# Two-layer sequence model: convolution with attention, then retention, with modulated MLPs

A Trainium2 kernel in Tile, and a series of changes to it. Each change is traced through the code, then its result is given.

Activations live in `self.res`, and the projections of activations split their operands into a high and a low float32r half; `mm3` adds three matmuls per product in PSUM. Weights stream through five `raw` slots and are split by `make_unit` into `wh` and `wl` tiles with three slots each. `tail` ends a block and starts the next normalisation by leaving `acc`, `both` and a deferred `add_res` in `self.begun`; `norm_proj` then interleaves `modulated` calls, which write the halves in `h`, with `part` calls, which multiply them. Inside `manual_schedule` the named engines keep the order of the code, elsewhere the scheduler may reorder ready work, and Tile derives the waits that the data needs from the traced accesses.

## The inputs

The reference program's inputs, by name, type and shape:

~~~text
x: float32 [1, 256, 1024]
c: float32 [1, 1024]
ctx: float32 [1, 256, 1024]
c_ctx: float32 [1024]
ada_w: float32 [2, 1024, 6144]
ada_b: float32 [2, 6144]
norm_mix_g: float32 [2, 1024]
norm_mlp_g: float32 [2, 1024]
mlp_w1: float32 [2, 1024, 4096]
mlp_w2: float32 [2, 4096, 1024]
ev_w_in: float32 [1, 1024, 2304]
ev_w_out: float32 [1, 1024, 1024]
hy_conv_w: float32 [1, 3, 1536]
hy_conv_b: float32 [1, 1536]
hy_w1: float32 [1, 33, 64]
hy_b1: float32 [1, 64]
hy_w2: float32 [1, 64, 64]
hy_b2: float32 [1, 64]
hy_w3: float32 [1, 64, 1024]
hy_freq: float32 [1, 64]
hy_decay: float32 [1, 2, 512]
hy_bias: float32 [1, 512]
attn_sink: float32 [1, 8]
od_w_in: float32 [1, 1024, 8192]
od_w_out: float32 [1, 2048, 1024]
ret_log_rate: float32 [1, 2, 4]
final_g: float32 [1024]
~~~

## The kernel

This version passes the check below. Parts that the changes do not touch are left out, as marked.

~~~python
import math
from contextlib import nullcontext
import numpy as np
import concourse.bass as bass
import concourse.tile as tile
from concourse import mybir
F32 = mybir.dt.float32
F32R = mybir.dt.float32r
BF16 = mybir.dt.bfloat16
AF = mybir.ActivationFunctionType
ALU = mybir.AluOpType
AX = mybir.AxisListType
P = 128
D = 1024
KT = 8
SEQ = 256
TOK = 512
D_FF = 4096
EPS = 1e-6
GRID_W = 64
HY = 512
NFREQ = 256
NEG = -1e30
TWO_PI = 2.0 * math.pi
MAGIC = 1.5 * 2.0**23
RET_HEADS = 4
MLP1_TAGS = ((("qh", "ql"), ("kh0", "kl0")), (("kh1", "kl1"), ("vh", "vl")))
PRIO = 400
NORM_PRIO = 700
START_PRIO = 2000
T2_MLP, T2_EVEN, T2_ODD = 8, 8, 6
EVEN_MORE = 1
SINE2 = 1
W_AT = 3
SLOT0 = (2, 2, 2)
SLOTS = ((1, 1, 1, 1, 0, 2), (1, 1, 1, 1, 1, 1), (1, 1, 1, 1, 1, 1), (1, 0, 1, 0, 0, 0))
SPREAD2 = 2
SH_A, SC_A, G_A, SH_M, SC_M, G_M = range(6)
PAR = {}
_n = 0
for _name, _w in (
    ("cc", 16), ("mix_g0", 8), ("mix_g1", 8), ("mlp_g0", 8), ("mlp_g1", 8), ("fin_g", 8),
# ... lines 43 to 47 left out
N_PAR = _n
CST = {}
# ... lines 50 to 53 left out
N_CST = _n
def unit_list():
    u = []
    def a(name, kts, c0):
        u.append((name, tuple(kts), tuple(range(c0, c0 + 128))))
    def b(name, cols, js=range(4)):
        for j in js:
            u.append((name, (2 * j, 2 * j + 1), tuple(cols)))
    def mlp(layer):
        def w1(g):
            if g == 0:
                b(f"w1_{layer}", range(512))
            for m in range(4 if g == 0 else 0, 8):
                a(f"w1_{layer}", range(8), g * 1024 + m * 128)
        def w2(g):
            for m in range(8):
                a(f"w2_{layer}", range(8 * g, 8 * g + 8), m * 128)
        w1(0)
        for g in range(1, 4):
            w1(g)
            w2(g - 1)
        w2(3)
    iq, ik, iv = 1536, 2048, 2176
    def qcols(t):
        return [*range(iq + 64 * t, iq + 64 * t + 64), *range(iq + 64 * (4 + t), iq + 64 * (4 + t) + 64)]
    b("ev_in", [*range(ik, ik + 128), *range(iv, iv + 128), *qcols(0), *qcols(1)])
    for t in (2, 3):
        u.append(("ev_in", tuple(range(8)), tuple(qcols(t))))
    for i in range(4):
        a("ev_in", range(8), 512 + 128 * i)
        a("ev_in", range(8), 1024 + 128 * i)
    for i in range(4):
        a("ev_in", range(8), 128 * i)
    b("ev_out", range(512), (2, 3, 0, 1))
    for m in range(4, 8):
        a("ev_out", range(8), 128 * m)
    mlp(0)
    for hd in range(RET_HEADS):
        b("od_in", [*range(256 * hd, 256 * hd + 256), *range(1024 + 256 * hd, 1024 + 256 * hd + 256)])
        if 0 < hd < 3:
            od_out_units(u, hd - 1)
        for base in (2048, 4096, 6144):
            b("od_in", range(base + 512 * hd, base + 512 * hd + 512))
    od_out_units(u, 2)
    od_out_units(u, 3)
    mlp(1)
    return u
def od_out_units(u, hd):
    for mp in range(4):
        u.append(("od_out", tuple(range(4 * hd, 4 * hd + 4)), tuple(range(256 * mp, 256 * mp + 256))))
class Build:
    def __init__(self, tc, I, out, dbg=None):
        self.tc, self.nc, self.I, self.out, self.dbg = tc, tc.nc, I, out, dbg
        nc = self.nc
        self.V, self.S, self.G, self.PE = nc.vector, nc.scalar, nc.gpsimd, nc.tensor
        self.queue, self.los = [], []
        self.engines = {mybir.EngineType.PE, mybir.EngineType.Activation, mybir.EngineType.DVE}
        self.n_units = len(unit_list())
        self.unit_made = 0
    def dump(self, name, ap):
        if self.dbg is not None and name in self.dbg:
            self.nc.sync.dma_start(self.dbg[name], ap)
    def mm(self, o, lhsT, rhs, start, stop):
        return self.PE.matmul(o, lhsT=lhsT, rhs=rhs, start=start, stop=stop)
    def mm3(self, o, lhs, rhs, first, last):
        (lh, ll), (rh, rl) = lhs, rhs
        self.mm(o, lh, rh, first, False)
        self.mm(o, lh, rl, False, False)
        self.last_mm = self.mm(o, ll, rh, False, last).ins
    def tt(self, o, a, b, op, eng=None):
        return (eng or self.V).tensor_tensor(o, a, b, op=op)
    def lo(self, o, x, hi, eng=None):
        return self.tt(o, x, hi.bitcast(F32), ALU.subtract, eng)
    def psm(self):
        return self.ps.tile([P, 512], F32, tag="m", name="psm", bufs=3)
    def psa(self):
        return self.ps.tile([P, 512], F32, tag="a", name="psa", bufs=3)
    def four(self):
        return [self.psm(), self.psm(), self.psm(), self.psa()]
    def psd(self):
        return self.ps.tile([P, 512], F32, tag="d", name="psd", bufs=1)
    def psn(self):
        return self.ps.tile([P, 512], F32, tag="n", name="psn", bufs=1)
    def t2(self, n=512):
        return self.tmp2.tile([P, n], F32, tag="t2", name="t2", bufs=self.n_t2)
    def nq(self):
        return self.tmp.tile([P, 512], F32, tag="nq", name="nq", bufs=4)
    def raw(self, src):
        t = self.wp.tile([P, 1024], F32, tag="raw", name="raw", bufs=5)
        self.last_dma = self.nc.sync.dma_start(t, src).ins
        return t
    def unit_raw(self):
        src = self.raw(self.I["w"][self.unit_made])
        self.unit_made += 1
        return src
    def make_unit(self, src=None):
        with self.tc.high_priority(PRIO):
            src = src or self.unit_raw()
            hi = self.wp.tile([P, 1024], F32R, tag="wh", name="wh", bufs=3)
            lo = self.wp.tile([P, 1024], F32R, tag="wl", name="wl", bufs=3)
            self.S.copy(hi, src)
            self.lo(lo, src, hi)
        return hi, lo
    def make_ahead(self):
        if self.unit_made < self.n_units:
            self.queue.append(self.make_unit())
    def unit(self, ahead=2):
        while len(self.queue) < ahead and self.unit_made < self.n_units:
            self.queue.append(self.make_unit())
        return self.queue.pop(0)
    def ada_mm(self, ps, kt, j, n, rhs):
        self.PE.matmul(
            ps[32 * j : 32 * j + 32, 0:n], lhsT=self.csil[:, kt, :], rhs=rhs,
            start=kt == 0, stop=kt == 7, tile_position=(0, 32 * j),
        )
    def ada_out(self, layer, ps, n, runs):
        sb = self.tmp.tile([P, n], F32, tag="ad", name="ad", bufs=1)
# ... lines 171 to 176 left out
        src = ps2[:, 0:n].rearrange("p (b j x) -> p j b x", b=nb, j=4)
        for vec, kt, nk, f in runs:
            nj = nk // nb
            m = self.mod[layer][:, vec, kt : kt + nk]
            p0 = PAR[f"ada_b{layer}"][0] + 8 * vec + kt
            bias = self.par[:, p0 : p0 + nk].rearrange("p (j b) -> p j b", b=nb).unsqueeze(3).to_broadcast([P, nj, nb, 2])
            self.tt(m.rearrange("p (j b) i -> p j b i", b=nb), src[:, f // nb : f // nb + nj, :, 0:2], bias, ALU.add)
            if vec in (SC_A, SC_M):
                g0 = PAR[("mix_g" if vec == SC_A else "mlp_g") + str(layer)][0] + kt
                g = self.par[:, g0 : g0 + nk].unsqueeze(2).to_broadcast([P, nk, 2])
                self.V.scalar_tensor_tensor(m, m, 1.0, g, op0=ALU.add, op1=ALU.mult)
    def ada_first(self, fg):
        raws = []
        for c in range(4):
            raws.append(self.raw(self.I["ada0"][fg, c]))
            if c == W_AT:
                self.first_raw = self.unit_raw()
        self.last_load = self.last_dma
        ps = self.psd() if fg % 2 == 0 else self.psa()
        for c in range(4):
            for h in range(2):
                for j in range(4):
                    self.ada_mm(ps, 2 * c + h, j, P, raws[c][:, 512 * h + P * j : 512 * h + P * j + P])
            if c < 3:
                yield 1
        for _ in self.ada_out(0, ps, P, [(SH_A, 2 * fg, 2, 0), (SC_A, 2 * fg, 2, 2)]):
            yield 1
        yield 1
    def ada(self, layer, *vecs):
        ps = self.psd()
        n = 256 * len(vecs)
        for kt in range(KT):
            raws = [self.raw(self.I["ada"][layer, v, kt]) for v in vecs]
# ... lines 210 to 216 left out
    def ada_v(self, layer, vec, n):
        acc = [self.tmp2.tile([P, 1024], F32, tag="ac", name="ac", bufs=2) for _ in range(n)]
        for kt in range(KT):
            src = self.raw(self.I["ada"][layer, vec, kt])
            for i, a in enumerate(acc):
                c = self.csil[:, kt, i : i + 1]
                if kt:
# ... lines 224 to 228 left out
        for j in range(4):
            for i, a in enumerate(acc):
                self.PE.matmul(
                    ps[32 * j : 32 * j + 32, 0:256], lhsT=self.sel[:, i], rhs=a[:, 256 * j : 256 * j + 256],
                    start=i == 0, stop=i == n - 1, tile_position=(0, 32 * j),
                )
        for x in self.ada_out(layer, ps, 256, [(vec, 0, 8, 0)]):
            yield x
            yield x
    def more(self, n=1):
        for _ in range(n):
            while self.adas:
                try:
                    if next(self.adas[0]):
                        return
                    break
                except StopIteration:
                    self.adas.pop(0)
    def all_adas(self):
        while self.adas:
            self.more()
    def square(self, kt, g):
        sq = self.nq()
        self.S.activation(sq[:, g], self.res[:, kt, g], AF.Square)
        return sq
    def sums(self, T, n):
        acc = self.nq()
        g = slice(0, T)
        first = self.square(0, g)
        for kt in range(1, n):
            sq = self.square(kt, g)
            self.tt(acc[:, g], (first if kt == 1 else acc)[:, g], sq[:, g], ALU.add)
        return acc
    def rstd(self, acc, n, g, psr):
        rs = self.rstd_first(acc, n, g)
        self.across(rs, (g.stop - g.start) // P, psr[:, g], self.nq())
        return psr[:, g]
    def rstd_first(self, acc, n, g):
        return self.inv_sqrt(self.rstd_sums(self.rstd_parts(acc, n, g), g), (g.stop - g.start) // P, D)
    def rstd_parts(self, acc, n, g):
        for kt in range(n, KT - 1):
            sq = self.square(kt, g)
            self.tt(acc[:, g], acc[:, g], sq[:, g], ALU.add)
        return [acc] + ([self.square(KT - 1, g)] if n < KT else [])
    def rstd_sums(self, parts, g, ps=None):
        nt = (g.stop - g.start) // P
        ps = self.psa() if ps is None else ps
        for i, x in enumerate(parts):
            for t in range(nt):
                ts = slice(g.start + t * P, g.start + t * P + P)
                self.mm(ps[:, 2 * t : 2 * t + 2], x[:, ts], self.ones[:, 0:2], i == 0 and t == 0, i == len(parts) - 1 and t == nt - 1)
        return ps[:, 0 : 2 * nt].rearrange("p (t x) -> p t x", x=2)[:, :, 0]
    def across(self, rs, n, ps, dg):
        self.mm(ps, self.ones, self.diagonal(rs, n, dg), True, True)
    def diagonal(self, rs, n, dg):
        dg = dg[:, : n * P]
        self.tt(
            dg.rearrange("p (t j) -> p t j", t=n),
            self.ident.unsqueeze(1).to_broadcast([P, n, P]),
            rs.unsqueeze(2).to_broadcast([P, n, P]), ALU.mult,
        )
        return dg
    def inv_sqrt(self, x, n, count, eps=EPS):
        V = self.V
        v, r, a = (self.small.tile([P, 4], F32, tag=f"nw{i}", name="nw")[:, :n] for i in range(3))
        self.S.activation(r, x, AF.Sqrt, bias=self.eps if eps else 0.0, scale=1.0 / count)
        V.tensor_scalar(v, x, 1.0 / count, eps, op0=ALU.mult, op1=ALU.add)
        V.reciprocal(r, r)
        V.scalar_tensor_tensor(a, r, -0.5, r, op0=ALU.mult, op1=ALU.mult)
        self.tt(a, a, v, ALU.mult)
        V.scalar_tensor_tensor(r, a, 1.5, r, op0=ALU.add, op1=ALU.mult)
        return r
    def modulated(self, layer, sh, sc, psr, h, kts, g, new):
        mod = self.mod[layer]
        parts = []
        for kt in kts:
            t = new()
            for i in range(2):
                s = slice(max(g.start, SEQ * i), min(g.stop, SEQ * i + SEQ))
                if s.start < s.stop:
                    parts.append((kt, t, s, mod[:, sc, kt, i : i + 1], mod[:, sh, kt, i : i + 1]))
        for kt, t, s, a, b in parts:
            r = psr[:, s.start - g.start : s.stop - g.start]
            self.V.scalar_tensor_tensor(t[:, s], self.res[:, kt, s], a, r, op0=ALU.mult, op1=ALU.mult)
            self.last_act = self.S.activation(h[kt][0][:, s], t[:, s], AF.Identity, bias=b).ins
            self.los.append((h[kt], t, s, b))
            self.lows(2)
    def lows(self, lag=0):
        while len(self.los) > lag:
            h, t, s, b = self.los.pop(0)
            self.last_lo = self.V.scalar_tensor_tensor(h[1][:, s], t[:, s], b, h[0][:, s].bitcast(F32), op0=ALU.add, op1=ALU.subtract).ins
    def norm_late(self, layer, sh, sc, h, part):
        lat = slice(0, SEQ)
        mod = self.mod[layer]
        dg = self.nq()
        self.V.memset(dg[:, SEQ : SEQ + 2], 1.0 / P)
        for i, (hi, lo) in enumerate(self.h_whole):
            x, y = (z.rearrange("p (k t) -> p k t", k=4)[:, :, SEQ:] for z in (hi, lo))
            shift = mod[:, sh, 4 * i : 4 * i + 4, :]
            self.S.copy(x, shift)
            self.lo(y, shift, x)
        with self.tc.high_priority(NORM_PRIO):
            for kt in range(KT):
                r, c = self.res[:, kt, lat], mod[:, sc, kt, 0:1]
                self.S.activation(h[kt][0][:, lat], r, AF.Copy, scale=c)
                self.V.scalar_tensor_tensor(h[kt][1][:, lat], r, c, h[kt][0][:, lat].bitcast(F32), op0=ALU.mult, op1=ALU.subtract)
        acc = self.sums(SEQ, 6)
        with self.tc.manual_schedule(engines={mybir.EngineType.PE}):
            for j in range(3):
                part(j, None, (0, 1))
            sums = self.rstd_sums(self.rstd_parts(acc, 6, lat), lat, self.psd())
            part(3, None, (0, 1))
            with self.tc.high_priority(NORM_PRIO):
                self.diagonal(self.inv_sqrt(sums, 2, D), 2, dg)
            ps = self.psn()
            self.mm(ps[:, : SEQ + 2], self.ones, dg[:, : SEQ + 2], True, True)
            self.rms = self.tmp2.tile([P, SEQ + 2], F32, tag="diff", name="rms", bufs=1)
            with self.tc.high_priority(NORM_PRIO):
                self.S.copy(self.rms, ps[:, : SEQ + 2])
    def norm_proj(self, layer, sh, sc, h, part):
        lat, ctx = slice(0, SEQ), slice(SEQ, TOK)
        acc, both, late = self.begun
        prio = lambda: self.tc.high_priority(NORM_PRIO)
        def mod(g, *kts, flush=False):
            with prio():
                self.modulated(layer, sh, sc, both if g is lat else other, h, kts, g, self.nq if flush else self.t2)
                if flush:
                    self.lows()
        with self.tc.manual_schedule(engines=self.engines):
            mod(lat, 0, 1, flush=True)
            late()
            part(0, lat, (0,))
            with prio():
                sums = self.rstd_sums(self.rstd_parts(acc, 6, ctx), ctx)
            part(0, lat, (1,))
            mod(lat, 2, 3, flush=True)
            with prio():
                dg = self.diagonal(self.inv_sqrt(sums, 2, D), 2, self.nq())
            self.make_ahead()
            part(1, lat, (0,))
            mod(lat, 4, 5, flush=True)
            with prio():
                other = self.psa()[:, ctx]
                self.mm(other, self.ones, dg, True, True)
            part(1, lat, (1,))
            mod(ctx, 0, 1)
            part(2, lat, (0, 1))
            mod(ctx, 2, 3)
            part(0, ctx, (0, 1))
            mod(ctx, 4, 5)
            part(1, ctx, (0, 1))
            mod(lat, 6, 7)
            part(2, ctx, (0, 1))
            with prio():
                self.lows()
            self.make_ahead()
            mod(ctx, 6, 7, flush=True)
            part(3, lat, (0, 1))
            self.make_ahead()
            part(3, ctx, (0, 1))
    def split(self, pool, tag, src, n):
        hi = pool.tile([P, n], F32R, tag=tag, name="hi")
        lo = pool.tile([P, n], F32R, tag=tag, name="lo")
        self.S.copy(hi, src)
        self.lo(lo, src, hi)
        return hi, lo
    def add_res(self, ps, layer, vec, m, g):
        for i in range(2):
            s = slice(max(g.start, SEQ * i), min(g.stop, SEQ * i + SEQ))
            if s.start < s.stop:
                r = self.res[:, m, s]
                self.V.scalar_tensor_tensor(r, ps[:, s], self.mod[layer][:, vec, m, i : i + 1], r, op0=ALU.mult, op1=ALU.add)
    def split_part(self, h, pss):
        us = {}
        def part(j, g, xs):
            if j not in us:
                us[j] = self.unit(1)
            wh, wl = us[j]
            for x in xs:
                kt = 2 * j + x
                for m in range(4):
                    c = x * 512 + m * 128
                    g = g or slice(0, SEQ + 2)
                    self.mm3(
                        pss[m][:, g], (wh[:, c : c + 128], wl[:, c : c + 128]), (h[kt][0][:, g], h[kt][1][:, g]),
                        kt == 0 and g.start == 0, kt == 7 and (g.stop == TOK or self.T == SEQ),
                    )
        return part
    def proj_k(self, h, pss, kts, first, last, u=None, x0=0, ms=range(4)):
        wh, wl = u or self.unit()
        for x, kt in enumerate(kts):
            for m in ms:
                c = (x + x0) * 512 + m * 128
                self.mm3(pss[m], (wh[:, c : c + 128], wl[:, c : c + 128]), h[kt], first and x == 0, last and x == len(kts) - 1)
    def proj_a(self, h, T, ps=None, u=None, g=None, kts=range(8)):
        ps = self.psm() if ps is None else ps
        wh, wl = u or self.unit()
        g = g or slice(0, T)
        for kt in kts:
            c = kt * 128
            self.mm3(ps[:, g], (wh[:, c : c + 128], wl[:, c : c + 128]), (h[kt][0][:, g], h[kt][1][:, g]), kt == 0, kt == 7)
        return ps
    def tail(self, h, T, layer, vec, ms):
        lat, ctx = slice(0, SEQ), slice(SEQ, TOK)
        acc = self.sums(TOK, 6)
        us = [self.unit(1) for _ in ms]
        pss = [self.psm() for _ in ms]
        both = self.psn()[:, lat]
        prio = lambda: self.tc.high_priority(NORM_PRIO)
        with self.tc.manual_schedule(engines=self.engines):
            self.proj_a(h, T, pss[0], us[0], lat)
            with prio():
                self.add_res(pss[0], layer, vec, ms[0], lat)
            self.make_ahead()
            self.proj_a(h, T, pss[1], us[1], lat)
            with prio():
                self.add_res(pss[1], layer, vec, ms[1], lat)
            self.proj_a(h, T, pss[0], us[0], ctx, kts=range(4))
            with prio():
                rs = self.rstd_first(acc, 6, lat)
                dg = self.diagonal(rs, 2, self.nq())
            self.proj_a(h, T, pss[0], us[0], ctx, kts=range(4, 8))
            self.add_res(pss[0], layer, vec, ms[0], ctx)
            self.proj_a(h, T, pss[1], us[1], ctx, kts=range(5))
            with prio():
                self.mm(both, self.ones, dg, True, True)
            self.make_ahead()
            self.proj_a(h, T, pss[1], us[1], ctx, kts=range(5, 8))
        self.begun = acc, both, lambda: self.add_res(pss[1], layer, vec, ms[1], ctx)
    def mlp(self, layer, T, spread=0, pool=None):
        tc = self.tc
        with nullcontext(pool) if pool else tc.tile_pool(name="mlp", bufs=1, reuse_waits="tile") as pool:
            if layer == 0:
                self.tmp2, self.n_t2 = pool, T2_MLP
            TW = T if layer == 0 else T + 2
            h = self.h_tiles(pool, TW)
            self.T = T
            first = self.four()
            part = self.split_part(h, first)
            if layer == 0:
                self.norm_proj(layer, SH_M, SC_M, h, part)
            else:
                self.norm_late(layer, SH_M, SC_M, h, part)
            hid = {}
            end = self.last_mm
            def evac(g, m, ps):
                if m == 0:
                    tags = [("hh", "hl")] * 2 if layer == 0 else MLP1_TAGS[g % 2]
                    hid[g] = [[pool.tile([P, 4 * T], F32R, tag=x, name="hid", bufs=1 if layer else 4) for x in pair] for pair in tags]
                hh, hl = hid[g][m // 4]
                sl = slice((m % 4) * T, (m % 4) * T + T)
                q = self.t2()
                if layer == 0:
                    r = self.t2()
                    self.S.activation(r[:, :T], ps[:, :T], AF.Relu)
                    self.tt(q[:, :T], r[:, :T], r[:, :T], ALU.mult)
                else:
                    self.tt(q[:, :TW], ps[:, :TW], self.rms, ALU.mult)
                def rest():
                    if layer:
                        self.S.activation(q[:, :T], q[:, :T], AF.Relu, bias=q[:, T : T + 1])
                        self.S.activation(q[:, :T], q[:, :T], AF.Square)
                    self.S.copy(hh[:, sl], q[:, :T])
                    self.lo(hl[:, sl], q[:, :T], hh[:, sl])
                return rest
            def w1(g):
# ... lines 495 to 499 left out
                for m in range(m0, 8):
                    evac(g, m, self.proj_a(h, TW, self.psa() if layer and g == 0 and m < 6 else None))()
                    with self.tc.issue_after(end), self.tc.issue_after(self.last_lo):
                        self.more(spread)
            def w2(g):
                hs = []
                for kt in range(8):
                    hh, hl = hid[g][kt // 4]
                    sl = slice((kt % 4) * T, (kt % 4) * T + T)
                    hs.append((hh[:, sl], hl[:, sl]))
                if layer and g == 3:
                    self.final(hs)
                    return
                for m in range(6 if g == 3 else 8):
                    self.add_res(self.proj_a(hs, T), layer, G_M, m, slice(0, T))
                    self.more(SPREAD2 - m % 2)
                if g == 3:
                    self.all_adas()
                    self.tail(hs, T, layer, G_M, (6, 7))
            w1(0)
            for g in range(1, 4):
                w1(g)
                w2(g - 1)
            w2(3)
    def h_tiles(self, pool, T):
        h = []
        self.h_whole = []
        for i in range(2):
            hh = pool.tile([P, 4 * T], F32R, tag=f"hx{i}", name="hx")
            hl = pool.tile([P, 4 * T], F32R, tag=f"hy{i}", name="hy")
            self.h_whole.append((hh, hl))
            h += [(hh[:, j * T : j * T + T], hl[:, j * T : j * T + T]) for j in range(4)]
        return h
    def sine(self, o, ps, n, par):
        V = self.V
        fr, b = par
        a = self.t2()[: 64, :n]
        k = self.t2()[: 64, :n]
        V.tensor_scalar(a, ps, b, fr, op0=ALU.add, op1=ALU.mult)
        yield
        V.tensor_scalar(k, a, 1.0 / TWO_PI, MAGIC, op0=ALU.mult, op1=ALU.add)
        yield
        V.tensor_scalar(k, k, MAGIC, None, op0=ALU.subtract)
        yield
        c1 = 6.28125
# ... lines 545 to 552 left out
    def filter_loads(self, pool):
        nc, I = self.nc, self.I
        self.hp = pool.tile([64, 384], F32, tag="c2", name="hyp")
        nc.sync.dma_start(self.hp, I["hyp"])
        row = pool.tile([1, 1536], F32, tag="pt", name="row")
        nc.sync.dma_start(row, I["hyrow"])
        for i in range(4):
            nc.sync.dma_start(self.res[:, 2 * i : 2 * i + 2], I["x"][:, 2 * i : 2 * i + 2])
        w3 = pool.tile([64, 1024], F32, tag="pt", name="w3")
        self.filter_in = w3, row
    def start(self, pool, h):
# ... lines 564 to 569 left out
        hid = pool.tile([64, 512], F32, tag="c2", name="hid")
        dexp = pool.tile([P, 2, 2, 512], F32, tag="zt", name="dexp")
        ht = self.ht = pool.tile([P, 2, 2, 512], F32, tag="zt", name="ht")
        def steps(g, n=99):
            for _ in range(n):
                if next(g, 0) == 0:
                    break
        with tc.manual_schedule(engines=engines):
            sq = {}
            def square(kt):
                sq[kt] = self.t2()
                S.activation(sq[kt], self.res[:, kt], AF.Square)
            def add(a, b, eng=None):
                self.tt(sq[a], sq[a], sq.pop(b), ALU.add, eng)
            def table(f):
                S.activation(self.small.tile([P, 4], F32, tag="pre", name="pre")[:, 0:1], self.eps, f)
# ... lines 586 to 605 left out
            pm2 = self.psa()
            self.mm(pm2[:64, :256], hp[:, 320:384], hid[:, 0:256], True, True)
            square(4)
            square(5)
# ... lines 610 to 622 left out
            nc.sync.dma_start(w3, self.I["w3"])
            rs = self.inv_sqrt(self.rstd_sums([sq[0]], everything), 4, D)
            def hts(t):
                psh = [self.psd() if t else self.psa(), self.psa()]
                for i in range(2):
                    self.mm(psh[i], hid[:, 256 + P * t : 384 + P * t], w3[:, 512 * i : 512 * i + 512], True, True)
                for i in range(2):
                    self.tt(ht[:, t, i], psh[i], dexp[:, t, i], ALU.mult)
            steps(ada, 3)
            psr = self.psn()
            self.across(rs, 4, psr, self.t2())
            sine = self.sine(hid[:, 256:512], pm2[:64, :256], 256, (fr, b2))
            steps(sine, SINE2)
            u = self.make_unit(self.first_raw)
            steps(ada)
            for fg in range(4):
                ks = (2 * fg, 2 * fg + 1)
                for kt in ks:
                    self.modulated(0, SH_A, SC_A, psr, h, (kt,), everything, self.nq)
                    self.lows()
                if fg < 3:
                    ada = self.ada_first(fg + 1)
                    steps(ada, 2)
                if fg == 0:
                    pss = self.four()
                    steps(sine)
                pk = lambda x, ms: self.proj_k(h, pss, ks[x : x + 1], fg == 0 and x == 0, fg == 3 and x == 1, u, x, ms)
                if fg == 2:
                    steps(ada, 2)
# ... lines 652 to 654 left out
                if fg < 3:
                    v = self.make_unit(self.first_raw)
                if fg == 2:
                    steps(ada)
                    hts(1)
                    G.memset(ht[0:1, 0, 1, :], 0.0)
                    acc = None
                    for i in range(4):
                        x = self.t2()
                        S.activation(x, ht[:, i // 2, i % 2], AF.Square)
                        if i:
                            self.last_sum = self.tt(acc, acc, x, ALU.add, self.G).ins
                        else:
                            acc = x
                    self.ht_sums = acc
                pk(1, (0, 1))
                if fg < 3:
# ... lines 672 to 677 left out
    def filter_norm(self, pool):
# ... lines 679 to 691 left out
        eo = pool.tile([P, 2, 2, 512], F32, tag="zt", name="eo")
# ... lines 693 to 696 left out
    def filter(self, pool):
# ... lines 698 to 701 left out
        self.hr = pool.tile([P, 2, 512], F32, tag="hr", name="hr")
        self.hi = pool.tile([P, 2, 512], F32, tag="hi", name="hi")
        self.hn = pool.tile([P, 512], F32, tag="hn", name="hn")
        def spec(o, tab, which, ft, real):
            ps = self.psm()
            for t in range(2):
                self.mm(ps, dft[:, tab, t, ft * 128 : ft * 128 + 128], eo[:, which, t], t == 0, t == 1)
            a = self.t2()
            self.tt(a, ps, rn, ALU.mult)
            if real:
                self.tt(a, a, bias, ALU.add)
            S.activation(o, a, AF.Copy, scale=self.cst[:, w0 + ft : w0 + ft + 1])
# ... lines 714 to 725 left out
    def conv(self, ps, idx, u=None):
        w0, b0 = PAR["conv_w"][0], PAR["conv_b"][0]
        w = [self.par[:, w0 + 12 * j + idx : w0 + 12 * j + idx + 1] for j in range(3)]
        u = self.t2() if u is None else u
        self.S.activation(u, ps, AF.Identity, scale=w[1], bias=self.par[:, b0 + idx : b0 + idx + 1])
        pv = ps.rearrange("p (g t) -> p g t", g=2)
        uv = u.rearrange("p (g t) -> p g t", g=2)
        self.V.scalar_tensor_tensor(uv[:, :, 1:], pv[:, :, :-1], w[0], uv[:, :, 1:], op0=ALU.mult, op1=ALU.add)
        self.V.scalar_tensor_tensor(uv[:, :, :-1], pv[:, :, 1:], w[2], uv[:, :, :-1], op0=ALU.mult, op1=ALU.add)
        return u
    def rope2d(self, ps, pool):
        return self.rope2d_of(self.rope2d_in(ps), pool)
    def rope2d_in(self, ps):
        x = self.t2()
        self.S.copy(x, ps)
        return x
    def rope2d_of(self, x, pool):
        sw = self.t2()
        lat = x[:, :SEQ]
        self.V.stream_shuffle(sw[:, :SEQ], lat, mask=[(i + 16) % 32 for i in range(32)])
        self.tt(sw[:, :SEQ], sw[:, :SEQ], self.rope[:, 1], ALU.mult)
        self.tt(lat, lat, self.rope[:, 0], ALU.mult)
        self.tt(lat, lat, sw[:, :SEQ], ALU.add)
        return self.split(pool, "c2", x, 512)
    def even(self):
        tc, nc, V, S, G, I = self.tc, self.nc, self.V, self.S, self.G, self.I
        with tc.tile_pool(name="even", bufs=1, reuse_waits="tile") as pool0:
            class Sized:
                bufs = {"c2": 10, "zt": 2, "x0": 1, "y": 4, "pt": 4}
                def tile(self, shape, dt, tag, name):
                    return pool0.tile(shape, dt, tag=tag, name=name, bufs=self.bufs.get(tag, 1))
            pool = Sized()
            self.tmp2, self.n_t2 = pool0, T2_EVEN
            self.rope = pool.tile([P, 2, SEQ], F32, tag="rope", name="rope")
            self.mask = pool.tile([P, 2, P], BF16, tag="mask", name="mask")
            self.identb = pool.tile([P, P], BF16, tag="identb", name="identb")
            self.dft_raw = pool.tile([P, 3, 2, 256], F32, tag="x0", name="dftraw")
            hy = [pool.tile([P, 2048], F32R, tag="y", name="hy") for _ in range(4)]
# ... lines 764 to 780 left out
            vz = pool.tile([P, 4, P], F32, tag="v", name="v")
            dft = []
            later = []
            def turn(i, z):
                if not zt:
                    zt.extend(pool.tile([P, 4, 512], F32R, tag="zt", name="zt") for _ in range(2))
# ... lines 787 to 793 left out
            def item(n):
# ... lines 795 to 808 left out
                else:
                    if x0 is None:
                        x0 = pool.tile([P, 4, 512], F32, tag="x0", name="x0")
# ... lines 812 to 817 left out
            with tc.manual_schedule(engines={mybir.EngineType.PE}):
# ... lines 819 to 837 left out
                def halves():
                    for n in range(2, 14):
                        yield from item(n)
                        if n == 2:
                            yield from self.filter(pool)
                fill = halves()
                def slot(n=1):
                    for _ in range(n):
                        next(fill, 0)
# ... lines 847 to 860 left out
                dh, dl = (pool.tile([P, 3, 2, 256], F32R, tag="pt", name="dft") for _ in range(2))
# ... lines 862 to 870 left out
            S.activation(self.small.tile([P, 4], F32, tag="pre", name="pre"), self.last_sm, AF.Sqrt)
            Y = {}
            for g in range(2):
                yh = pool.tile([P, 2, 2, 512], F32R, tag="y", name="yh")
                yl = pool.tile([P, 2, 2, 512], F32R, tag="y", name="yl")
# ... lines 876 to 898 left out
            ch = pool.tile([P, 4, 512], F32R, tag="zt", name="ch")
            cl = pool.tile([P, 4, 512], F32R, tag="zt", name="cl")
# ... lines 901 to 925 left out
    def attention(self, pool, t, k, vz, cat):
        V, S = self.V, self.S
        half = [slice(64 * u, 64 * u + 64) for u in range(2)]
        e = [[], []]
        st = [[self.small.tile([P, 4], F32, tag=f"at{i}", name="at", bufs=4) for i in range(4)] for _ in range(2)]
# ... lines 931 to 973 left out
        def turn(x):
            if not turned:
                turned.extend(pool.tile([P, 6, SEQ], F32, tag="pt", name="pt") for _ in range(2))
# ... lines 977 to 991 left out
        def values():
            ps = self.psn()
            for keys, n, cols in ((range(4), 4, slice(0, SEQ)), (range(2, 4), 2, slice(SEQ, 512))):
                for i, kt in enumerate(keys):
                    for u in range(2):
                        self.PE.matmul(
                            ps[half[u], cols], lhsT=vz[:, kt, half[u]], rhs=turned[u][:, kt if n == 4 else kt + 2],
                            start=i == 0, stop=i == n - 1, tile_position=(0, 64 * u),
                        )
            cat[4 + t] = self.split(pool, "c2", ps, 512)
        return [lambda x=x: scores(x) for x in range(3)], [lambda x=x: turn(x) for x in range(3)], values
    def odd(self, stop=False):
        tc, nc, V, S, G, I = self.tc, self.nc, self.V, self.S, self.G, self.I
        with tc.tile_pool(name="odd", bufs=1, reuse_waits="tile") as pool:
            self.tmp2, self.n_t2 = pool, T2_ODD
            h = self.h_tiles(pool, TOK)
            rope = pool.tile([P, 6, SEQ], F32, tag="rope", name="rope1")
            nc.sync.dma_start(rope, I["rope1"])
            diff = pool.tile([P, 2, 512], F32, tag="diff", name="diff")
            nc.sync.dma_start(diff, I["diff"])
            tri = pool.tile([P, 2, P], F32, tag="tri", name="tri")
            nc.sync.dma_start(tri, I["tri"])
            lg = pool.tile([P, 8], F32, tag="lg", name="lg")
# ... lines 1015 to 1031 left out
            def heads_qk(hd):
# ... lines 1033 to 1040 left out
                qh = pool.tile([P, 2, 2, SEQ], F32R, tag="qh", name="qh")
                ql = pool.tile([P, 2, 2, SEQ], F32R, tag="ql", name="ql")
                k = [
                    (pool.tile([P, 2, TOK], F32R, tag=f"kh{d}", name="kh"), pool.tile([P, 2, TOK], F32R, tag=f"kl{d}", name="kl"))
# ... lines 1045 to 1047 left out
                def put(hi, lo, x):
                    S.copy(hi, x)
                    self.lo(lo, x, hi)
# ... lines 1051 to 1063 left out
            def values():
# ... lines 1065 to 1073 left out
                vh = pool.tile([P, 4, 512], F32R, tag="vh", name="vh")
                vl = pool.tile([P, 4, 512], F32R, tag="vl", name="vl")
# ... lines 1076 to 1079 left out
            def scores(hd, q, k):
                out = []
                for d in range(2):
                    E = self.t2()
# ... lines 1084 to 1091 left out
                    sh = pool.tile([P, 896], F32R, tag=f"sh{d}", name="sh")
                    sl = pool.tile([P, 896], F32R, tag=f"sl{d}", name="sl")
# ... lines 1094 to 1108 left out
            def gates():
                sg = pool.tile([P, 2, 2, 512], F32, tag="sg", name="sg")
# ... lines 1111 to 1127 left out
            def outs(s, v, sg):
                for t in range(2):
                    ss = self.small.tile([P, 4], F32, tag="ss", name="ss")[:, :2]
# ... lines 1131 to 1143 left out
            def yt(sg):
                yh = pool.tile([P, 4, SEQ], F32R, tag="yh", name="yth", bufs=2)
                yl = pool.tile([P, 4, SEQ], F32R, tag="yl", name="ytl", bufs=2)
# ... lines 1147 to 1188 left out
    def qk_part(self, h):
        banks = [self.psm() for _ in range(3)]
        us = {}
        def part(j, g, xs):
            if j not in us:
                us[j] = self.unit(1)
            wh, wl = us[j]
            for x in xs:
                kt = 2 * j + x
                for b in (2,) if g.start else (0, 1):
                    for m in range(2):
                        c = x * 512 + (m + (2 if b else 0)) * 128
                        self.mm3(
                            banks[b][:, m * SEQ : m * SEQ + SEQ], (wh[:, c : c + 128], wl[:, c : c + 128]),
                            (h[kt][0][:, g], h[kt][1][:, g]), kt == 0 and m == 0, kt == 7 and m == 1,
                        )
        return banks, part
    def run(self, stop=None):
        tc, nc, V, S, G, I = self.tc, self.nc, self.V, self.S, self.G, self.I
        from contextlib import ExitStack
        with ExitStack() as es:
            self.keep = es.enter_context(tc.tile_pool(name="keep", bufs=1))
            self.small = es.enter_context(tc.tile_pool(name="small", bufs=2))
            self.tmp = es.enter_context(tc.tile_pool(name="tmp", bufs=1))
            self.wp = es.enter_context(tc.tile_pool(name="wp", bufs=3))
            self.ps = es.enter_context(tc.tile_pool(name="ps", bufs=4, space=bass.MemoryType.PSUM))
# ... lines 1215 to 1217 left out
            self.par = keep.tile([P, N_PAR], F32, tag="par", name="par")
            nc.sync.dma_start(self.par, I["par"])
            self.cst = keep.tile([P, N_CST], F32, tag="cst", name="cst")
            nc.sync.dma_start(self.cst, I["cst"])
            self.ident = self.cst[:, CST["ident"][0] : CST["ident"][1]]
            self.res = keep.tile([P, KT, TOK], F32, tag="res", name="res")
            self.ones = keep.tile([P, P], F32, tag="ones", name="ones")
            V.memset(self.ones, 1.0)
            self.eps = keep.tile([P, 1], F32, tag="eps", name="eps")
            V.memset(self.eps, EPS)
            self.csil = keep.tile([P, KT, 32], F32, tag="csil", name="csil")
            V.memset(self.csil, 0.0)
            self.sel = keep.tile([P, 2, 32], F32, tag="sel", name="sel")
# ... lines 1231 to 1233 left out
            self.nsink = keep.tile([P, 8], F32, tag="nsink", name="nsink")
            s0 = PAR["sink"][0]
            V.tensor_scalar(self.nsink, self.par[:, s0 : s0 + 8], -1.0, None, op0=ALU.mult)
            self.mod = [keep.tile([P, 6, KT, 2], F32, tag=f"mod{i}", name="mod") for i in range(2)]
# ... lines 1238 to 1248 left out
    def final(self, hs):
        lat = slice(0, SEQ)
        f0 = PAR["fin_g"][0]
        banks = [[self.psa(), self.psa()], [self.psa(), self.psn()]]
        scaled = {}
        sums = self.psd()
        def product(m):
            ps = self.proj_a(hs, SEQ)
            with self.tc.high_priority(NORM_PRIO):
                self.add_res(ps, 1, G_M, m, lat)
        def scale(m):
            with self.tc.high_priority(NORM_PRIO):
                scaled[m] = self.t2(SEQ)
                g = self.par[:, f0 + m : f0 + m + 1]
                if m < 7:
                    self.S.activation(scaled[m], self.res[:, m, lat], AF.Copy, scale=g)
                else:
                    self.V.tensor_scalar(scaled[m], self.res[:, m, lat], g, None, op0=ALU.mult)
        def turn(m):
            for t in range(2):
                c = (m % 4) * P
                self.PE.transpose(banks[t][m // 4][:, c : c + P], scaled[m][:, t * P : t * P + P], self.ident)
        with self.tc.manual_schedule(engines={mybir.EngineType.PE}):
            for m in range(6):
                product(m)
                scale(m)
                if m > 1:
                    turn(m - 2)
            acc = self.sums(SEQ, 6)
            product(6)
            scale(6)
            turn(4)
            product(7)
            turn(5)
            with self.tc.high_priority(NORM_PRIO):
                parts = self.rstd_parts(acc, 6, lat)
            scale(7)
            turn(6)
            sums = self.rstd_sums(parts, lat, sums)
            turn(7)
        with self.tc.high_priority(NORM_PRIO):
            rs = self.inv_sqrt(sums, 2, D)
            for t in range(2):
                y = self.wp.tile([P, 1024], F32, tag="raw", name="y", bufs=5)
                for i in range(2):
                    o, r = y[:, 512 * i : 512 * i + 512], rs[:, t : t + 1]
                    if i == 0:
                        self.S.activation(o, banks[t][i], AF.Copy, scale=r)
                    else:
                        self.V.tensor_scalar(o, banks[t][i], r, None, op0=ALU.mult)
                    (self.nc.sync if i == 0 else self.nc.scalar).dma_start(self.out[t, :, 512 * i : 512 * i + 512], o)
# ... lines 1300 to 1345 left out
def arrange(a):
    f = {}
    def feat(v):
        return np.asarray(v).reshape(-1, P).T
# ... lines 1350 to 1356 left out
    def put(name, v):
        par[:, PAR[name][0] : PAR[name][1]] = v
# ... lines 1359 to 1366 left out
    put("sink", np.tile(a["attn_sink"], (P, 1)))
    put("rate", np.tile(a["ret_log_rate"][0].reshape(1, 8), (P, 1)))
# ... lines 1369 to 1399 left out
def kernel(**inputs):
# ... lines 1401 to 1404 left out
    I = {
        n: nc.dram_tensor(f"in_{n}", v.shape, mybir.dt.from_np(v.dtype), kind="ExternalInput").ap()
        for n, v in arrays.items()
    }
    out = nc.dram_tensor("out", (2, P, D), F32, kind="ExternalOutput").ap()
# ... lines 1410 to 1414 left out
~~~

## The check

Each version is built for the chip and then run in the instruction-level simulator with its race detector on. The run must end, and the outputs must be finite and agree with the reference within bounds. A version can fail by a data race (a PSUM bank conflict among them), a semaphore race, a deadlock, NaN or inf, wrong values, a read of memory that it has not written, or a refusal by the build. The simulator fills memory that was never written with NaN and refuses most reads of bytes that still belong to an earlier tile. Tile gives a tile its slot at its first write; tiles of one tag take their slots in the order in which the code first writes them, while other ready work may be reordered; a deadlock over slots is found when the kernel is built.

## Change 1, to the kernel above

~~~diff
--- before.py
+++ after.py
@@ -298,11 +298,11 @@
         self.tt(a, a, v, ALU.mult)
         V.scalar_tensor_tensor(r, a, 1.5, r, op0=ALU.add, op1=ALU.mult)
         return r
-    def modulated(self, layer, sh, sc, psr, h, kts, g, new):
+    def modulated(self, layer, sh, sc, psr, h, kts, g):
         mod = self.mod[layer]
         parts = []
         for kt in kts:
-            t = new()
+            t = self.nq()
             for i in range(2):
                 s = slice(max(g.start, SEQ * i), min(g.stop, SEQ * i + SEQ))
                 if s.start < s.stop:
@@ -349,24 +349,24 @@
         lat, ctx = slice(0, SEQ), slice(SEQ, TOK)
         acc, both, late = self.begun
         prio = lambda: self.tc.high_priority(NORM_PRIO)
-        def mod(g, *kts, flush=False):
+        def mod(g, *kts):
             with prio():
-                self.modulated(layer, sh, sc, both if g is lat else other, h, kts, g, self.nq if flush else self.t2)
-                if flush:
-                    self.lows()
+                self.modulated(layer, sh, sc, both if g is lat else other, h, kts, g)
         with self.tc.manual_schedule(engines=self.engines):
-            mod(lat, 0, 1, flush=True)
+            mod(lat, 0, 1)
             late()
+            with prio():
+                parts = self.rstd_parts(acc, 6, ctx)
+            mod(lat, 2, 3)
             part(0, lat, (0,))
             with prio():
-                sums = self.rstd_sums(self.rstd_parts(acc, 6, ctx), ctx)
+                sums = self.rstd_sums(parts, ctx)
             part(0, lat, (1,))
-            mod(lat, 2, 3, flush=True)
             with prio():
                 dg = self.diagonal(self.inv_sqrt(sums, 2, D), 2, self.nq())
             self.make_ahead()
+            mod(lat, 4, 5)
             part(1, lat, (0,))
-            mod(lat, 4, 5, flush=True)
             with prio():
                 other = self.psa()[:, ctx]
                 self.mm(other, self.ones, dg, True, True)
@@ -377,13 +377,13 @@
             part(0, ctx, (0, 1))
             mod(ctx, 4, 5)
             part(1, ctx, (0, 1))
+            self.make_ahead()
             mod(lat, 6, 7)
             part(2, ctx, (0, 1))
+            mod(ctx, 6, 7)
+            part(3, lat, (0, 1))
             with prio():
                 self.lows()
-            self.make_ahead()
-            mod(ctx, 6, 7, flush=True)
-            part(3, lat, (0, 1))
             self.make_ahead()
             part(3, ctx, (0, 1))
     def split(self, pool, tag, src, n):
@@ -638,7 +638,7 @@
             for fg in range(4):
                 ks = (2 * fg, 2 * fg + 1)
                 for kt in ks:
-                    self.modulated(0, SH_A, SC_A, psr, h, (kt,), everything, self.nq)
+                    self.modulated(0, SH_A, SC_A, psr, h, (kt,), everything)
                     self.lows()
                 if fg < 3:
                     ada = self.ada_first(fg + 1)
~~~

The change gives every `modulated` temporary an `nq` tile, removes `flush` from `mod`, hoists `rstd_parts` ahead of `part(0, lat, (0,))` and moves several `mod`, `make_ahead` and `lows` calls. Two things are to be checked: whether each low half in `h` is written before the `part` that reads it, and whether the four `nq` slots cover `acc`, the squares, `dg` and temporaries pending in `self.los`.

In `norm_proj`, `modulated` appends one entry per tile, and `lows(2)` pops the oldest once three are queued. `mod(lat, 0, 1)` leaves `h[0]` and `h[1]` pending, and `mod(lat, 2, 3)` emits them before `part(0, lat, (0,))`. Each later `mod` emits the pair before it, and `lows()` precedes `part(3, ctx, (0, 1))`. Every low half precedes its reader in the code.

Tag `nq` has four slots. `acc` holds one, the temporaries of kt 0 and 1 hold two, and the square of kt 7 from `rstd_parts` holds the fourth. The first `scalar_tensor_tensor` of `mod(lat, 2, 3)` needs a fifth.

`acc` and the square are freed by `rstd_sums`, behind `part(0, lat, (0,))` on PE. That part needs the low half of `h[0]`, which `lows(2)` places behind the waiting write on DVE; the Trainium skill's page "PSUM — Partial Sum Buffer" calls that queue strict FIFO. Those low halves alone free the two temporaries. The circle closes. The `raw` loads fill their five slots as well, since the work that frees them, such as `self.lo` of the units, queues behind the same write.

Verdict: it deadlocks.

Result: the version deadlocked.

~~~text
DeadlockException: Deadlock detected!
Tile raw_2919 (needed by I-2920, InstDMACopy from kernel.py::143) is waiting for a slot of tag 'raw' (without tag= or offset=, a tile's tag is its name) of pool 'wp' (bufs=5); all of that tag's slots are held by raw_2608, raw_2744, raw_2816, raw_2876, raw_2914.
Tile nq_2560 (needed by I-2562, InstTensorScalarPtr from kernel.py::312) is waiting for a slot of tag 'nq' (without tag= or offset=, a tile's tag is its name) of pool 'tmp' (bufs=4); all of that tag's slots are held by nq_2371, nq_2548, nq_2549, nq_2558.
If the tiles on a line above must be live at the same time, raise bufs= for their tag or give some of them another tag.
  line 1410, in kernel: with tile.TileContext(nc, schedule_with_timeline_sim=True) as tc:
~~~

## Change 2, to the kernel above

~~~diff
--- before.py
+++ after.py
@@ -349,24 +349,24 @@
         lat, ctx = slice(0, SEQ), slice(SEQ, TOK)
         acc, both, late = self.begun
         prio = lambda: self.tc.high_priority(NORM_PRIO)
-        def mod(g, *kts, flush=False):
+        def mod(g, *kts):
             with prio():
-                self.modulated(layer, sh, sc, both if g is lat else other, h, kts, g, self.nq if flush else self.t2)
-                if flush:
-                    self.lows()
+                self.modulated(layer, sh, sc, both if g is lat else other, h, kts, g, self.t2)
         with self.tc.manual_schedule(engines=self.engines):
-            mod(lat, 0, 1, flush=True)
+            mod(lat, 0, 1)
             late()
+            with prio():
+                parts = self.rstd_parts(acc, 6, ctx)
+            mod(lat, 2, 3)
             part(0, lat, (0,))
             with prio():
-                sums = self.rstd_sums(self.rstd_parts(acc, 6, ctx), ctx)
+                sums = self.rstd_sums(parts, ctx)
             part(0, lat, (1,))
-            mod(lat, 2, 3, flush=True)
             with prio():
                 dg = self.diagonal(self.inv_sqrt(sums, 2, D), 2, self.nq())
             self.make_ahead()
+            mod(lat, 4, 5)
             part(1, lat, (0,))
-            mod(lat, 4, 5, flush=True)
             with prio():
                 other = self.psa()[:, ctx]
                 self.mm(other, self.ones, dg, True, True)
@@ -377,13 +377,13 @@
             part(0, ctx, (0, 1))
             mod(ctx, 4, 5)
             part(1, ctx, (0, 1))
+            self.make_ahead()
             mod(lat, 6, 7)
             part(2, ctx, (0, 1))
+            mod(ctx, 6, 7)
+            part(3, lat, (0, 1))
             with prio():
                 self.lows()
-            self.make_ahead()
-            mod(ctx, 6, 7, flush=True)
-            part(3, lat, (0, 1))
             self.make_ahead()
             part(3, ctx, (0, 1))
     def split(self, pool, tag, src, n):
~~~

The change draws all `norm_proj` temporaries from `t2`, removes `flush` from `mod`, hoists `rstd_parts` and moves several `mod`, `make_ahead` and `lows` calls. Two things are to be checked: whether each low half left in `self.los` is written before the `part` that reads it, and whether `acc`, the squares and `dg` in `nq` and the pending temporaries in `t2` always find a slot.

`lows(2)` leaves two entries queued, so each `mod` writes the low halves of the pair before it. `mod(lat, 2, 3)` writes kt 0 and 1 ahead of `part(0, lat, (0,))`; `mod(lat, 4, 5)` writes 2 and 3 ahead of `part(1, lat, (0,))`; `mod(ctx, 0, 1)` writes 4 and 5 ahead of `part(2, lat, (0, 1))`. Later, `mod(lat, 6, 7)` writes ctx 4 and 5, `mod(ctx, 6, 7)` writes lat 6 and 7 before `part(3, lat, (0, 1))`, and `lows()` writes ctx 6 and 7 before `part(3, ctx, (0, 1))`. Every reader follows its writer.

In `nq` stand only `acc` and the squares of kt 6 and 7, three of four slots; the add into `acc` frees the square of kt 6, and `rstd_sums` frees the other two before `diagonal` writes `dg`. `rstd_parts` follows `late()`, which writes the ctx part of `self.res` that the last square reads.

In `t2` at most three temporaries are live: two queued and the one written just before `lows(2)` pops. The tag has eight slots, six in `odd`. The DVE work that waits on PE, in `inv_sqrt` and on `other`, stands behind the low halves that the earlier `part` calls need, and the moved `make_ahead` follows the last reads of the units of j 0 and 1.

Verdict: it passes the check.

Result: the version passed the check.

## Change 3, to the kernel above

~~~diff
--- before.py
+++ after.py
@@ -361,7 +361,7 @@
             with prio():
                 sums = self.rstd_sums(self.rstd_parts(acc, 6, ctx), ctx)
             part(0, lat, (1,))
-            mod(lat, 2, 3, flush=True)
+            mod(lat, 2, 3)
             with prio():
                 dg = self.diagonal(self.inv_sqrt(sums, 2, D), 2, self.nq())
             self.make_ahead()
~~~

The change drops `flush=True` from `mod(lat, 2, 3)`, so its temporaries come from `t2` and its low halves may stay queued in `self.los`. Two things are to be checked: whether the eight `t2` slots (six in `odd`) hold the queued temporaries until their reads, and whether the low half of `h[2]` for `lat` is written before `part(1, lat, (0,))` reads it.

`mod(lat, 2, 3)` now writes two `t2` tiles, and `lows(2)` keeps both entries because only two are queued. The next call, `mod(lat, 4, 5, flush=True)`, takes its tiles from `nq`, so two of the eight slots (six in `odd`) are held until the queued low halves have read them. The slots suffice.

`part(1, lat, (0,))` covers kt 2. For each m, `mm3` issues `self.mm(o, lh, rl, False, False)`, where `rl` is `h[2][1][:, lat]`, a slice of the first `hy` tile. Up to this line only `mod(lat, 0, 1, flush=True)` has written that tile, in the columns of `h[0]` and `h[1]`. The entry of kt 2 is popped when `mod(lat, 4, 5, flush=True)` appends a third one, and that call stands after the part. `h[3]` escapes, since its entry is popped before `part(1, lat, (1,))`.

With no earlier writer of that slice there is nothing in it for the matmul to wait on; the later write is only ordered behind the read. PE therefore reads `hy` bytes that this tile has never written and that still belong to an earlier tile, which the simulator refuses.

Verdict: it reads memory that it has not written, or goes out of bounds.

Result: the version read memory that it had not written, or went out of bounds.

~~~text
RuntimeError: Attempt to read data for sbuf tensor hy_2539 (id: 358) accessed memory that's potentially conflicting with
  - yl_1936 (line 756, 
~~~

## Change 4, on top of change 2

~~~diff
--- before.py
+++ after.py
@@ -106,7 +106,7 @@
         self.tc, self.nc, self.I, self.out, self.dbg = tc, tc.nc, I, out, dbg
         nc = self.nc
         self.V, self.S, self.G, self.PE = nc.vector, nc.scalar, nc.gpsimd, nc.tensor
-        self.queue, self.los = [], []
+        self.queue = []
         self.engines = {mybir.EngineType.PE, mybir.EngineType.Activation, mybir.EngineType.DVE}
         self.n_units = len(unit_list())
         self.unit_made = 0
@@ -298,11 +298,11 @@
         self.tt(a, a, v, ALU.mult)
         V.scalar_tensor_tensor(r, a, 1.5, r, op0=ALU.add, op1=ALU.mult)
         return r
-    def modulated(self, layer, sh, sc, psr, h, kts, g, new):
+    def modulated(self, layer, sh, sc, psr, h, kts, g):
         mod = self.mod[layer]
         parts = []
         for kt in kts:
-            t = new()
+            t = self.nq()
             for i in range(2):
                 s = slice(max(g.start, SEQ * i), min(g.stop, SEQ * i + SEQ))
                 if s.start < s.stop:
@@ -311,12 +311,8 @@
             r = psr[:, s.start - g.start : s.stop - g.start]
             self.V.scalar_tensor_tensor(t[:, s], self.res[:, kt, s], a, r, op0=ALU.mult, op1=ALU.mult)
             self.last_act = self.S.activation(h[kt][0][:, s], t[:, s], AF.Identity, bias=b).ins
-            self.los.append((h[kt], t, s, b))
-            self.lows(2)
-    def lows(self, lag=0):
-        while len(self.los) > lag:
-            h, t, s, b = self.los.pop(0)
-            self.last_lo = self.V.scalar_tensor_tensor(h[1][:, s], t[:, s], b, h[0][:, s].bitcast(F32), op0=ALU.add, op1=ALU.subtract).ins
+        for kt, t, s, a, b in parts:
+            self.last_lo = self.V.scalar_tensor_tensor(h[kt][1][:, s], t[:, s], b, h[kt][0][:, s].bitcast(F32), op0=ALU.add, op1=ALU.subtract).ins
     def norm_late(self, layer, sh, sc, h, part):
         lat = slice(0, SEQ)
         mod = self.mod[layer]
@@ -351,22 +347,20 @@
         prio = lambda: self.tc.high_priority(NORM_PRIO)
         def mod(g, *kts):
             with prio():
-                self.modulated(layer, sh, sc, both if g is lat else other, h, kts, g, self.t2)
+                self.modulated(layer, sh, sc, both if g is lat else other, h, kts, g)
         with self.tc.manual_schedule(engines=self.engines):
             mod(lat, 0, 1)
             late()
-            with prio():
-                parts = self.rstd_parts(acc, 6, ctx)
-            mod(lat, 2, 3)
             part(0, lat, (0,))
             with prio():
-                sums = self.rstd_sums(parts, ctx)
+                sums = self.rstd_sums(self.rstd_parts(acc, 6, ctx), ctx)
             part(0, lat, (1,))
+            mod(lat, 2, 3)
             with prio():
                 dg = self.diagonal(self.inv_sqrt(sums, 2, D), 2, self.nq())
             self.make_ahead()
+            part(1, lat, (0,))
             mod(lat, 4, 5)
-            part(1, lat, (0,))
             with prio():
                 other = self.psa()[:, ctx]
                 self.mm(other, self.ones, dg, True, True)
@@ -376,15 +370,13 @@
             mod(ctx, 2, 3)
             part(0, ctx, (0, 1))
             mod(ctx, 4, 5)
+            self.make_ahead()
             part(1, ctx, (0, 1))
-            self.make_ahead()
             mod(lat, 6, 7)
             part(2, ctx, (0, 1))
             mod(ctx, 6, 7)
+            self.make_ahead()
             part(3, lat, (0, 1))
-            with prio():
-                self.lows()
-            self.make_ahead()
             part(3, ctx, (0, 1))
     def split(self, pool, tag, src, n):
         hi = pool.tile([P, n], F32R, tag=tag, name="hi")
@@ -638,8 +630,7 @@
             for fg in range(4):
                 ks = (2 * fg, 2 * fg + 1)
                 for kt in ks:
-                    self.modulated(0, SH_A, SC_A, psr, h, (kt,), everything, self.nq)
-                    self.lows()
+                    self.modulated(0, SH_A, SC_A, psr, h, (kt,), everything)
                 if fg < 3:
                     ada = self.ada_first(fg + 1)
                     steps(ada, 2)
~~~

The change removes `self.los` and `lows`, has `modulated` write its low halves before returning, draws its temporaries from `nq`, and reorders calls in `norm_proj`. Two things are to be checked: whether the four `nq` slots cover `acc`, the squares, `dg` and each call's temporaries in the engines' fixed order, and whether each `mod` precedes every `part` that reads its tiles of `h`.

Tag `nq` has four slots, and each `modulated` call now frees its temporaries itself, because its second loop writes all its low halves before it returns. At `mod(lat, 0, 1)` the slots hold `acc` and two temporaries. Those two are released on DVE before `rstd_parts` adds the square of kt 6 into `acc`, which frees that square too.

At `mod(lat, 2, 3)` the holders are `acc`, the square of kt 7 and two temporaries: exactly four. The first two are freed by `rstd_sums`, which stands before `part(0, lat, (1,))` on PE and waits only on earlier work. `dg` is written after the temporaries of kt 2 and 3 are released, and at `mod(lat, 4, 5)` it makes three. From `mod(ctx, 0, 1)` on, only two are needed. In `start` each call uses one. The two moved `make_ahead` calls follow `part(0, ctx, (0, 1))` and `part(1, ctx, (0, 1))`, so the unit slots of j 0 and j 1 come free ahead of them.

`mod(lat, 0, 1)`, `(2, 3)`, `(4, 5)` and `(6, 7)` stand before `part(0, ...)`, `part(1, ...)`, `part(2, ...)` and `part(3, ...)` for `lat`, and the four ctx calls likewise stand before the ctx parts. Both halves of `h` are thus written before any matmul reads them.

Verdict: it passes the check.

Result: the version passed the check.

## Change 5, to the kernel above

~~~diff
--- before.py
+++ after.py
@@ -365,8 +365,8 @@
             with prio():
                 dg = self.diagonal(self.inv_sqrt(sums, 2, D), 2, self.nq())
             self.make_ahead()
+            mod(lat, 4, 5)
             part(1, lat, (0,))
-            mod(lat, 4, 5, flush=True)
             with prio():
                 other = self.psa()[:, ctx]
                 self.mm(other, self.ones, dg, True, True)
@@ -377,13 +377,13 @@
             part(0, ctx, (0, 1))
             mod(ctx, 4, 5)
             part(1, ctx, (0, 1))
+            self.make_ahead()
             mod(lat, 6, 7)
             part(2, ctx, (0, 1))
+            mod(ctx, 6, 7)
+            part(3, lat, (0, 1))
             with prio():
                 self.lows()
-            self.make_ahead()
-            mod(ctx, 6, 7, flush=True)
-            part(3, lat, (0, 1))
             self.make_ahead()
             part(3, ctx, (0, 1))
     def split(self, pool, tag, src, n):
~~~

The change moves `mod(lat, 4, 5)` ahead of `part(1, lat, (0,))`, drops `flush` from it and from `mod(ctx, 6, 7)`, and moves a `make_ahead` and the final `lows`. Two things are to be checked: whether every low half queued in `self.los` is written before the `part` that reads it, and whether the `t2` slots cover queued and new temporaries in the fixed DVE and Activation order.

`mod(lat, 0, 1, flush=True)` and `mod(lat, 2, 3, flush=True)` still empty `self.los`, so the low halves of kt 0 to 3 precede `part(0, ...)` and `part(1, ...)` for `lat`. The moved `mod(lat, 4, 5)` leaves two entries; `mod(ctx, 0, 1)` pops both, since each append makes three, and it stands before `part(2, lat, (0, 1))`. `mod(ctx, 2, 3)`, `mod(ctx, 4, 5)` and `mod(lat, 6, 7)` write the pairs that ctx parts 0, 1 and 2 read. `mod(ctx, 6, 7)` writes lat 6 and 7 before `part(3, lat, (0, 1))`, and `lows()` writes ctx 6 and 7 before `part(3, ctx, (0, 1))`. Each reader has its writer ahead of it.

From `mod(lat, 4, 5)` on, temporaries come from `t2`. At most three are live, two queued and one just written, against eight slots or six. The write on DVE never needs a slot that a later low half frees. `nq` peaks at `acc`, the square of kt 7 and the two tiles of kt 2 and 3, which is four. The moved `make_ahead` follows `part(1, ctx, (0, 1))`, behind the last reads of the units of j 0 and 1, so a `wh` and a `wl` slot come free.

Verdict: it passes the check.

Result: the version passed the check.

## Change 6, on top of change 5

~~~diff
--- before.py
+++ after.py
@@ -365,8 +365,8 @@
             with prio():
                 dg = self.diagonal(self.inv_sqrt(sums, 2, D), 2, self.nq())
             self.make_ahead()
+            part(1, lat, (0,))
             mod(lat, 4, 5)
-            part(1, lat, (0,))
             with prio():
                 other = self.psa()[:, ctx]
                 self.mm(other, self.ones, dg, True, True)
@@ -377,13 +377,13 @@
             part(0, ctx, (0, 1))
             mod(ctx, 4, 5)
             part(1, ctx, (0, 1))
-            self.make_ahead()
             mod(lat, 6, 7)
             part(2, ctx, (0, 1))
-            mod(ctx, 6, 7)
-            part(3, lat, (0, 1))
             with prio():
                 self.lows()
+            self.make_ahead()
+            mod(ctx, 6, 7, flush=True)
+            part(3, lat, (0, 1))
             self.make_ahead()
             part(3, ctx, (0, 1))
     def split(self, pool, tag, src, n):
~~~

The change puts `mod(lat, 4, 5)` after `part(1, lat, (0,))`, still unflushed, and restores `lows`, `make_ahead` and the flushed `mod(ctx, 6, 7)` before `part(3, lat, (0, 1))`. Two things are to be checked: whether the low halves of `h[4]` and `h[5]` for `lat` are written before `part(2, lat, (0, 1))`, and whether the `nq` and `t2` temporaries find slots in the fixed engine order.

`mod(lat, 4, 5)` queues two entries behind a `self.los` that `mod(lat, 2, 3, flush=True)` left empty. `mod(ctx, 0, 1)` appends two more; the third entry makes `lows(2)` pop kt 4 and the fourth makes it pop kt 5. That call stands before `part(2, lat, (0, 1))`, the first reader of `h[4]` and `h[5]`. Its own writes wait on `other`, whose matmul precedes `part(1, lat, (1,))` on PE and reads `dg`, written earlier, so the delayed low halves wait on nothing behind their reader. The order holds. For kt 6 and 7, `lows()` and the flushed `mod(ctx, 6, 7, flush=True)` both precede `part(3, lat, (0, 1))`.

In `t2` the peak is three tiles, kt 4 and 5 queued plus the first ctx tile, against eight slots or six in `odd`. In `nq`, the tiles of kt 2 and 3 stand beside `acc` and the square of kt 7, four in all, and `rstd_sums` frees the latter two on PE before `part(0, lat, (1,))`. `dg` is read by the matmul into `other`, long before the flushed ctx call takes two tiles. Every first write finds a slot that earlier work frees.

Verdict: it passes the check.

Result: the version passed the check.
